# A change to a kernel

A Trainium2 kernel in Tile. Each change is traced through the code before it is run; then its result is given, and at the end why.

## The inputs

From the reference program:

~~~python
D_MODEL = 1024
BATCH = 1
SEQ = 512
DEPTH = 2
N_A = DEPTH // 2
N_B = DEPTH - N_A
HEAD_DIM = 64
MEM_LEN = 256
N_MEM_HEADS = 4
MEM_WIDTH = N_MEM_HEADS * HEAD_DIM
MIX_WIDTH = D_MODEL - MEM_WIDTH
CONV_CH = MIX_WIDTH
CONV_WIDTH = 31
N_FOX_HEADS = MIX_WIDTH // HEAD_DIM
D_FF = 2816
FFN_CONV_WIDTH = 3
BLOCK_Q = 128
RMS_EPS = 1e-6
LN_EPS = 1e-5
GRID_W = 64
CHUNK = 128
Q_BLOCK = 128
D_A = D_MODEL // 2
H_A = 8
HD_A = D_A // H_A
D_B = D_MODEL // 2
H_B = D_B // HEAD_DIM
KV_HEADS = 2
Q_PER_KV = H_B // KV_HEADS
D_KV = KV_HEADS * HEAD_DIM
ROPE_AXIS_DIM = HEAD_DIM // 2
ROPE_THETA = 10000.0
EPS = 1e-6
SPLITS = (D_A, D_A, D_A, D_B, D_KV, D_KV, D_B)
D_IN = sum(SPLITS)
D_MIX = D_A + D_B
_drawn_inputs = setup_inputs
def setup_inputs(seed=0):
    out = dict(first_inputs(seed))
    for name, value in second_inputs(seed + 1).items():
        if name != "x":
            out[name + "_2"] = value
    return out
def setup_inputs(seed=0):
    import zlib
    import numpy as np
    out = dict(_drawn_inputs(seed))
    spreads = {}
    factors = {'ln_b': 2.724, 'g_mem': 6.029, 'ln_a_b_2': 3.948, 'q_norm_g_2': 8.0, 'k_norm_g_2': 8.0}
    for name, (base, spread) in spreads.items():
        noise = np.random.default_rng([zlib.crc32(name.encode()), seed]).standard_normal(out[name].shape)
        drawn = base * np.exp(spread * noise) if base else spread * noise
        out[name] = __import__('jax').numpy.asarray(drawn.astype(out[name].dtype))
    for name, factor in factors.items():
        out[name] = (out[name] * factor).astype(out[name].dtype)
    return out
~~~

## The kernel

This version passes the check below. Parts that the changes do not touch are left out, as marked.

~~~python
from collections import deque
from contextlib import ExitStack
import concourse.bass as bass
import concourse.tile as tile
from concourse import mybir
from concourse._compat import with_exitstack
F32 = mybir.dt.float32
F32R = mybir.dt.float32r
I32 = mybir.dt.int32
AF = mybir.ActivationFunctionType
ALU = mybir.AluOpType
AX = mybir.AxisListType
ENG = mybir.EngineType
S = 512
D = 1024
KD = 8
MEM = 256
DFF = 2816
NP = DFF // 128
CH = 768
TAPS = 31
STEPS = 6
TAP0 = 4 * STEPS
NT = TAPS - TAP0
VW = S + 32
VAW = 256 + 12
RMS_EPS = 1e-6
LN_EPS = 1e-5
GROUPS = [list(range(0, 6)), list(range(6, 12)), list(range(12, 17)), list(range(17, 22))]
def ffn_steps():
    steps, todo = [], []
    for g, pairs in enumerate(GROUPS):
        for n, i in enumerate(pairs):
            steps.append(("pair", i))
            if n >= 1:
                steps += todo[:3]
                todo = todo[3:]
        steps += todo
        todo = [("down", g, m) for m in range(8)]
    return steps + todo
def weight_plan():
    plan = []
    def add(*names, cols=1024):
        plan.extend((n, cols) for n in names)
# ... lines 45 to 66 left out
    for l in range(2):
        add(f"bk{l}")
        add(*[f"bq{l}.{t}" for t in range(4)])
        add(*[f"bw{l}.{c}" for c in range(4)])
        add(f"bv{l}", f"bh{l}.0", f"bh{l}.1", f"bh{l}.2", f"ws{l}", f"bh{l}.3")
        add(*[f"bu{l}.{t}" for t in range(4)])
        add(*[f"bg{l}.{t}" for t in range(4)])
        add(*[f"bo{l}.{m}" for m in range(8)])
    offs, at = {}, 0
# ... lines 76 to 79 left out
PLAN, OFFS, WTOTAL = weight_plan()
ORDER = [n for n, _ in PLAN]
PCOLS = [
# ... lines 83 to 91 left out
PTOTAL = _at
OPB = 34
YB = 16
FOXS = (3,)
WRAW = 3
WLO = 3
WHI = 4
THB = 4
GF = 2
WARM = 16
VB = 3
SUBS = 4
@with_exitstack
def two_blocks_kernel(ctx: ExitStack, tc: tile.TileContext, xT, memT, wflat, params, ident_d, mask_d,
                      rope, sbrow, pgrow, out):
    nc = tc.nc
    V, A, G, T = nc.vector, nc.scalar, nc.gpsimd, nc.tensor
    gp = ctx.enter_context(tc.tile_pool(name="gp", bufs=1))
    pp = ctx.enter_context(tc.tile_pool(name="pp", bufs=1, space=bass.MemoryType.PSUM))
    def op(dt=F32R, n="op"):
        return gp.tile([128, 512], dt, tag="op", name=n, bufs=OPB)
    def ps(tag, bufs):
        return pp.tile([128, 512], F32, tag=tag, name=tag, bufs=bufs)
    def ps_mm():
        return ps("mm", 4)
    def ps_s():
        return ps("s", 2)
    def ps_t():
        return ps("t", 2)
    def small(shape, n, bufs=4):
        return gp.tile(shape, F32, tag=n, name=n, bufs=bufs)
    prm = gp.tile([128, PTOTAL], F32, name="prm")
    gmix = gp.tile([128, 16], F32, name="gmix")
    ident = gp.tile([128, 128], F32, name="ident")
    identr = gp.tile([128, 128], F32R, name="identr")
    maskr = gp.tile([128, 128], F32R, name="maskr")
    mraw = op(F32, "mraw")[:, :128]
    ones = gp.tile([128, 128], F32, name="ones")
    onesr = gp.tile([128, 128], F32R, name="onesr")
    gfp = gp.tile([128, 8], F32, name="gfp")
    qg8 = gp.tile([128, 2], F32, name="qg8")
    x = [gp.tile([128, S], F32, name=f"x{k}") for k in range(KD)]
    def P(name, i=0, w=1):
        if name == "g_mix":
            return gmix[:, i:i + w]
        o = POFF[name][0] + i
        return prm[:, o:o + w]
    def tt(o, a, b, f):
        V.tensor_tensor(out=o, in0=a, in1=b, op=f)
    def stt(o, a, s, b, f0, f1):
        V.scalar_tensor_tensor(out=o, in0=a, scalar=s, in1=b, op0=f0, op1=f1)
    def ts(o, a, s1, f0, s2=None, f1=None):
        if f1 is None:
            V.tensor_scalar(out=o, in0=a, scalar1=s1, scalar2=None, op0=f0)
        else:
            V.tensor_scalar(out=o, in0=a, scalar1=s1, scalar2=s2, op0=f0, op1=f1)
    def act(o, a, f, **k):
        A.activation(out=o, in_=a, func=f, **k)
    def f32(ap):
        return ap.bitcast(F32)
    def mm(o, l, r, start, stop):
        T.matmul(out=o, lhsT=l, rhs=r, start=start, stop=stop)
    def mm3(o, lh, ll, rh, rl, start, stop):
        mm(o, lh, rh, start, False)
        mm(o, lh, rl, False, False)
        mm(o, ll, rh, False, stop)
# ... lines 158 to 160 left out
    def later(n, fn):
        delayed.append((clock[0] + n, fn))
    def tick():
        clock[0] += 1
        while delayed and min(d[0] for d in delayed) <= clock[0]:
            i = min(range(len(delayed)), key=lambda j: delayed[j][0])
            delayed.pop(i)[1]()
        if back:
            back.popleft()()
    def flush():
        while delayed:
            i = min(range(len(delayed)), key=lambda j: delayed[j][0])
            delayed.pop(i)[1]()
    def drain():
        while back or delayed:
            tick()
    def run(gen, n=None):
        for _ in gen:
            tick()
            if n is not None:
                n -= 1
                if n == 0:
                    return False
        return True
    def chain(gens):
        for g in gens:
            yield from g
    def split(src, hi, lo, n=0):
        A.copy(hi, src)
        if n:
            later(n, lambda: tt(lo, src, f32(hi), ALU.subtract))
        else:
            tt(lo, src, f32(hi), ALU.subtract)
    def split_scaled(src, s, hi, lo, n=0):
        act(hi, src, AF.Copy, scale=s)
        if n:
            later(n, lambda: stt(lo, src, s, f32(hi), ALU.mult, ALU.subtract))
        else:
            stt(lo, src, s, f32(hi), ALU.mult, ALU.subtract)
    wat = {"dma": 0, "split": 0}
    raws, parts = {}, {}
    def wdma_to(i):
        while wat["dma"] <= min(i, len(ORDER) - 1):
            n = wat["dma"]
            off, c = OFFS[ORDER[n]]
            raws[n] = gp.tile([128, 1024], F32, tag="wraw", name="wraw", bufs=WRAW)
            nc.sync.dma_start(out=raws[n][:, :c], in_=wflat[off:off + 128 * c].rearrange("(p c) -> p c", p=128))
            wat["dma"] += 1
    def wsplit_to(i):
        while wat["split"] <= min(i, len(ORDER) - 1):
            n = wat["split"]
            wdma_to(n)
            if ORDER[n][:2] in ("cd", "ws"):
                return
            c = OFFS[ORDER[n]][1]
            raw = raws.pop(n)
            hi = gp.tile([128, 1024], F32R, tag="whi", name="whi", bufs=WHI)
            lo = gp.tile([128, 1024], F32R, tag="wlo", name="wlo", bufs=WLO)
# ... lines 219 to 222 left out
    def raw_weights(name):
        i = ORDER.index(name)
        assert wat["split"] == i
        wdma_to(i + 2)
        wat["split"] += 1
        return raws.pop(i)
    def weights(name):
        i = ORDER.index(name)
        wsplit_to(i)
        return i, parts.pop(i)
    def mt(name, ops, evac, ks=None, ahead=2):
        i, (hi, lo) = weights(name)
        o = ps_mm()
        n = len(ops)
        w = ops[0][0].shape[-1]
        for e, k in enumerate(ks or range(n)):
            c = slice(k * 128, (k + 1) * 128)
            mm3(o[:, :w], hi[:, c], lo[:, c], ops[k][0], ops[k][1], e == 0, e == n - 1)
            if e == 1:
                wsplit_to(i + ahead)
            yield
        evac(o)
    def mts(names, ops, evacs):
        ws = []
        for n in names:
            i, w = weights(n)
            ws.append(w)
        os = [ps_mm() for _ in names]
        for k in range(KD):
            c = slice(k * 128, (k + 1) * 128)
            for (hi, lo), o in zip(ws, os):
                mm3(o, hi[:, c], lo[:, c], ops[k][0], ops[k][1], k == 0, k == KD - 1)
            yield
        wsplit_to(i + 2)
        for e, o in zip(evacs, os):
            e(o)
    def token_major(names, ops, width, per, evac, ahead=2):
        nb = ops[0][0].shape[-1] // 128
        os = [ps_mm() for _ in range(nb)]
        for c, n in enumerate(names):
            i, (hi, lo) = weights(n)
            for kk in range(min(per, KD - c * per)):
                k = c * per + kk
                w = slice(kk * width, (kk + 1) * width)
                for t in range(nb):
                    b = slice(t * 128, (t + 1) * 128)
                    mm3(os[t][:, :width], ops[k][0][:, b], ops[k][1][:, b], hi[:, w], lo[:, w],
                        k == 0, k == KD - 1)
                    if kk == 0 and t == 1:
                        wsplit_to(i + ahead)
                    yield
        for t in range(nb):
            evac(t, os[t])
    def token_blocks(names, ops, width, per, evac):
        ws = []
        for n in names:
            i, w = weights(n)
            ws.append(w)
        for t in range(ops[0][0].shape[-1] // 128):
            o = ps_mm()
            b = slice(t * 128, (t + 1) * 128)
            for k in range(KD):
                hi, lo = ws[k // per]
                w = slice(k % per * width, (k % per + 1) * width)
                mm3(o[:, :width], ops[k][0][:, b], ops[k][1][:, b], hi[:, w], lo[:, w], k == 0, k == KD - 1)
                if k % 2:
                    yield
# ... lines 290 to 292 left out
    def colsum(srcs, rhs, w=1):
        nb = srcs[0].shape[-1] // 128
        o = ps_t()
        ov = o[:, :nb * len(srcs) * w].rearrange("p (b s w) -> p b s w", b=nb, w=w)
        for s, src in enumerate(srcs):
            for b in range(nb):
                mm(ov[:, b, s, :], src[:, b * 128:(b + 1) * 128], rhs, True, True)
        return ov
    def rsqrt(o, v):
        n = v.shape[-1]
        i = gp.tile([128, 40], I32, tag="rsi", name="rsi", bufs=1)[:, :n]
        t = gp.tile([128, 40], F32, tag="rst", name="rst", bufs=1)[:, :n]
        ts(i, v.bitcast(I32), 1, ALU.logical_shift_right)
        ts(o.bitcast(I32), i, -1.0, ALU.mult, float(0x5F3759DF), ALU.add)
        for _ in range(3):
            tt(t, o, o, ALU.mult)
            stt(t, t, -0.5, v, ALU.mult, ALU.mult)
            stt(o, t, 1.5, o, ALU.add, ALU.mult)
    def spread_a(r, w=128):
        nb = r.shape[1]
        R = gp.tile([128, 4, 128], F32, tag="spread", name="spread", bufs=1)
        V.tensor_copy(R[:, :nb, :].rearrange("p b (g w) -> p b g w", w=w),
                      r.unsqueeze(3).to_broadcast([128, nb, 128 // w, w]))
        return R, nb
    def spread_b(Rn, dst):
        R, nb = Rn
        o = ps_t()
        for b in range(nb):
            T.transpose(out=o[:, b * 128:(b + 1) * 128], in_=R[:, b, :], identity=ident)
        A.copy(dst, o[:, :nb * 128])
    def rb_tile():
        return gp.tile([128, S], F32, tag="rb", name="rb", bufs=1)
    class Sq:
        def __init__(self, n=S, tag="ss"):
            self.ss = gp.tile([128, n], F32, tag=tag, name=tag, bufs=1)
            self.n = n
            self.first = True
        def add(self, src, n=0, **k):
            if self.first:
                act(self.ss, src, AF.Square, **k)
                self.first = False
                return
            q = gp.tile([128, S], F32, tag="sq", name="sq", bufs=2)[:, :self.n]
            act(q, src, AF.Square, **k)
            if n:
                later(n, lambda: tt(self.ss, self.ss, q, ALU.add))
            else:
                tt(self.ss, self.ss, q, ALU.add)
    class Norm:
        def __init__(self, sq, d=D, eps=RMS_EPS):
            self.sq, self.d, self.eps = sq, d, eps
        def a(self):
            c = colsum([self.sq.ss], ones[:, 0:1])[:, :, 0, 0]
            n = c.shape[-1]
            v = small([128, 4], "var")
            self.r = small([128, 4], "rs4")
            ts(v[:, :n], c, 1.0 / self.d, ALU.mult, self.eps, ALU.add)
            rsqrt(self.r[:, :n], v[:, :n])
            self.R = spread_a(self.r[:, :n].unsqueeze(2))
        def b(self, dst=None):
            self.rb = rb_tile() if dst is None else dst
            spread_b(self.R, self.rb)
    def feed(k, gname, gi, sq=None, h=None, n=0):
        h = h or (op(), op())
        split_scaled(x[k], P(gname, gi + k), h[0], h[1], n)
        if sq is not None:
            sq.add(x[k], n)
        return h
    def residual(hs, sq, gname, gi):
        def done(m, o):
            tt(x[m], x[m], o, ALU.add)
            hs.append(feed(m, gname, gi, sq, None, 1))
        return done
    HALVES = ((slice(0, 64), slice(64, 128)), (slice(64, 128), slice(0, 64)))
    def stack_hi(src, tiles, dup):
        for hh, (r, o) in enumerate(HALVES):
            t = tiles[2 * hh] if dup else tiles[hh]
            A.copy(t[r], src[r])
            if dup:
                A.copy(t[o], src[r])
    def stack_lo(src, tiles, dup):
        for hh, (r, o) in enumerate(HALVES):
            if dup:
                h, l = tiles[2 * hh], tiles[2 * hh + 1]
                tt(l[r], src[r], f32(h[r]), ALU.subtract)
                A.copy(l[o], f32(l[r]))
            else:
                t = tiles[hh]
                tt(t[o], src[r], f32(t[r]), ALU.subtract)
    class Pair:
        def __init__(self, wp, nks, value, mask, sink):
            self.wp, self.nks, self.value, self.mask, self.sink = wp, nks, value, mask, sink
            self.nj = nks[-1] // 128
            self.scale = None
        def begin(self):
            self.sums = small([128, 8], "sums", 3)
            self.p = [[None] * 4 for _ in range(2)]
            self.t, self.turned = [None] * 2, [None] * 2
        def scores(self, hh, i):
            nk = self.nks[i]
            self.s = ps_s()
            q = slice(i * 128, (i + 1) * 128)
            terms = self.terms[hh]
            for a, (st, mv) in enumerate(terms):
                mm(self.s[:, :nk], st[:, q], mv[:, :nk], a == 0, a == len(terms) - 1 and not self.mask)
            if self.mask:
                mm(self.s[:, nk - 128:nk], identr, maskr, False, True)
        def maxima(self, hh, i):
            self.nm = small([128, 1], "nmx")
            V.reduce_max(out=self.nm, in_=self.s[:, :self.nks[i]], axis=AX.X, negate=True)
            if self.scale:
                tt(self.nm, self.nm, self.scale(hh, i), ALU.mult)
        def exps(self, hh, i):
            nk = self.nks[i]
            p = self.wp.tile([128, nk], F32, tag=f"p{i}", name=f"p{i}", bufs=3)
            self.p[hh][i] = p
            c = 4 * hh + i
            act(p, self.s[:, :nk], AF.Exp, bias=self.nm, scale=self.scale(hh, i) if self.scale else 1.0,
                accum_out=self.sums[:, c:c + 1])
        def first(self, j):
            return next(i for i, nk in enumerate(self.nks) if nk > j * 128)
        def turn(self, hh, j):
            i0 = self.first(j)
            self.t[hh] = ps_t()
            for i in range(i0, 4):
                T.transpose(out=self.t[hh][:, (i - i0) * 128:(i - i0 + 1) * 128],
                            in_=self.p[hh][i][:, j * 128:(j + 1) * 128], identity=ident)
        def turn_out(self, hh, j):
            w = (4 - self.first(j)) * 128
            th = self.wp.tile([128, S], F32, tag="th", name="th", bufs=THB)[:, :w]
            if hh == 0:
                A.copy(th, self.t[hh][:, :w])
            else:
                V.tensor_copy(th, self.t[hh][:, :w])
            self.turned[hh] = th
        def product(self, j):
            if j == 0:
                self.o = ps_mm()
            v = self.value(j)
            i0 = self.first(j) * 128
            for hh, (r, _) in enumerate(HALVES):
                mm(self.o[r, i0:], v[:, r], self.turned[hh], j == 0, j == self.nj - 1)
        def sums_a(self):
            ri = small([128, 8], "rinv", 2)
            V.reciprocal(out=ri, in_=self.sums)
            self.R = spread_a(ri.rearrange("p (h b) -> p b h", h=2), 64)
        def sums_b(self):
            self.rb = self.wp.tile([128, S], F32, tag="arb", name="arb", bufs=1)
            spread_b(self.R, self.rb)
        def finish(self):
            on = self.wp.tile([128, S], F32, tag="on", name="on", bufs=1)
            tt(on, self.o, self.rb, ALU.mult)
            self.sink(on)
    def attention(pairs, fill):
        for n in range(len(pairs) + 1):
            a = pairs[n] if n < len(pairs) else None
            b = pairs[n - 1] if n else None
            if a:
                a.begin()
# ... lines 452 to 477 left out
    def mem_attention(wp, qs, ks, vs, outs, qd_tile):
        pairs = []
        for t in range(2):
            def value(j, t=t):
                c = slice(j * 256 + t * 128, j * 256 + (t + 1) * 128)
                return vs[:, c]
            def sink(on, t=t):
                outs[t] = (op(), op())
                split(on, outs[t][0], outs[t][1], 1)
            p = Pair(wp, [256] * 4, value, False, sink)
            def prep(p=p, t=t):
                qd = [qd_tile() for _ in range(4)]
                stack_hi(qs[t], qd, True)
                stack_lo(qs[t], qd, True)
                p.terms = [[(qd[2 * hh + a], ks[t][:, hh * 256:(hh + 1) * 256]) for a in range(2)]
                           for hh in range(2)]
# ... lines 494 to 497 left out
    wp0 = ln0.enter_context(tc.tile_pool(name="l0", bufs=1, reuse_waits="tile"))
    dp = ln0.enter_context(tc.tile_pool(name="dram", bufs=1, space=bass.MemoryType.DRAM))
    part = ExitStack()
    wp = part.enter_context(tc.tile_pool(name="l0a", bufs=1, reuse_waits="tile"))
# ... lines 502 to 506 left out
    wdma_to(1)
    for k in range(3, KD):
        nc.sync.dma_start(out=x[k], in_=xT[k * 128:(k + 1) * 128, :])
    nc.sync.dma_start(out=prm, in_=params)
# ... lines 511 to 523 left out
    mrb = wp0.tile([128, MEM], F32, name="mrb")
    def mem_feed(c):
        hi, lo = op(), op()
        for a in range(2):
            cs = slice(a * MEM, (a + 1) * MEM)
            m_sq.add(mem_raw[c][:, cs])
            split_scaled(mem_raw[c][:, cs], P("g_mem", 2 * c + a), hi[:, cs], lo[:, cs])
            mem_ops.append((hi[:, cs], lo[:, cs]))
# ... lines 532 to 536 left out
    def load(i):
        raws4[i] = wp0.tile([128, 4, VW - 4], F32, tag="vr", name="vr", bufs=3)
        for r in range(4):
            nc.gpsimd.dma_start(out=raws4[i][32 * r:32 * r + 32, :, :],
                                in_=parked[i].rearrange("(g c) n -> c g n", g=4)[:, :, r:r + VW - 4])
    def conv(i):
        w = raw_weights(f"cd.{i}")
        o = ps_mm()
        for t in range(STEPS):
            for g in range(4):
# ... lines 547 to 556 left out
    def last_taps(i, v):
        def tap(n):
            if n == 0:
                vc.append(op(F32, "vc"))
            y = vc[i]
            src, w = v[:, TAP0 + n:TAP0 + n + S], P("w_dw_a", i * NT + n)
            if n == 0:
                act(y, src, AF.Identity, scale=w, bias=P("b_dw_a", i))
            else:
                stt(y, src, w, y, ALU.mult, ALU.add)
        taps.extend([lambda n=n: tap(n) for n in range(NT)])
    centre = {}
    vq = Sq()
    def centre_c():
        centre["c"] = colsum([vc[0]], ones[:, 0:1])[:, :, 0, 0]
    def centre_a():
        mu = small([128, 4], "mu")
        ts(mu, centre["c"], 1.0 / 128, ALU.mult)
        centre["R"] = spread_a(mu.unsqueeze(2))
    def centre_b():
        centre["b"] = op(F32, "mub")
        spread_b(centre["R"], centre["b"])
    def centred(i):
        tt(vc[i], vc[i], centre["b"], ALU.subtract)
        if i == 0:
            moments(0)
    def moments(i):
        vq.add(vc[i])
        if i:
            tt(vs, vs if i > 1 else vc[0], vc[i], ALU.add)
    def gated(i, oa, og):
        v = wp0.tile([128, VW], F32, tag="v", name="v", bufs=VB)
        V.memset(v[:, :30], 0.0)
        V.memset(v[:, S + 30:], 0.0)
        g = wp0.tile([128, S], F32, tag="gg", name="gg", bufs=1)
        tt(g, og, norm.rb, ALU.mult)
        act(g, g, AF.Sigmoid, bias=P("b_glu", 6 + i))
        tt(v[:, 30:S + 30], oa, norm.rb, ALU.mult)
        stt(v[:, 30:S + 30], v[:, 30:S + 30], P("b_glu", i), g, ALU.add, ALU.mult)
        d = dp.tile([128, VW], F32, tag="vd", name="vd", bufs=6)
# ... lines 597 to 599 left out
        if i < 3:
            load(i)
    h, hold = [], [ps_mm(), ps_mm()]
    with tc.manual_schedule():
        warm = op(F32, "warm").bitcast(mybir.dt.bfloat16)[:, :S]
        V.memset(warm, 0.0)
        A.copy(small([128, 1], "ov"), warm[:, :1])
        o = ps_t()
        for _ in range(WARM):
# ... lines 609 to 613 left out
        wsplit_to(1)
        ws = [weights(n)[1] for n in ("ga.0", "gg.0")]
        order = [(0, 0), (0, 1), (1, 0), (0, 2), (1, 1)]
        for k in range(3, KD):
            order += [(0, k), (1, k - 1)]
        done = 0
        for m, k in order + [(1, KD - 1)]:
            c = slice(k * 128, (k + 1) * 128)
            mm3(hold[m], ws[m][0][:, c], ws[m][1][:, c], h[k][0], h[k][1], k == 0, k == KD - 1)
            if (m, k) in ((0, 6), (0, 7)):
                wsplit_to(k - 4)
            if m == 0:
                if k + 3 < KD:
                    h.append(feed(k + 3, "g_mix", 0))
                if k > 2:
                    for _ in range(2):
                        if done < KD:
                            sq.add(x[done])
                            done += 1
# ... lines 633 to 636 left out
        tt(gfp, P("g_final", 0, 8), P("pre_g", 0, 8), ALU.mult)
        ts(qg8, P("qn", 0, 2), 0.125, ALU.mult)
        wsplit_to(3)
    pause = [lambda: None] * 5
# ... lines 641 to 650 left out
    def gate(i):
        pair = []
        yield from mt(f"ga.{i}", h, pair.append)
        yield from mt(f"gg.{i}", h, pair.append)
        gated(i, *pair)
    with tc.manual_schedule():
        run(gate(1))
        run(gate(2))
    memk = [[], []]
    memv = [op(F32, "memv") for _ in range(2)]
    def mem_key(l):
        def evac(o):
            kf = wp0.tile([128, MEM], F32, tag="mkf", name="mkf", bufs=2)
            tt(kf, o[:, :MEM], mrb, ALU.mult)
            kt = op()
            memk[l].append(kt)
            t = [kt[:, :MEM], kt[:, MEM:]]
            later(28 * l, lambda: stack_hi(kf, t, False))
            later(28 * l + 1, lambda: stack_lo(kf, t, False))
        return evac
    def mem_value(l, ahead=2):
        def evac(t, o):
            cs = slice(t * 256, (t + 1) * 256)
            act(memv[l][:, cs], o[:, :256], AF.Copy, scale=m_norm.r[:, t:t + 1])
        return token_major([f"mv{l}.{c}" for c in range(2)], mem_ops, 256, 4, evac, ahead)
    def queries(to, alloc, nm):
        def evac(o):
            q = alloc()
            stt(q, o, 0.125, nm.rb, ALU.mult, ALU.mult)
            to.append(q)
        return evac
    qs = []
    to_q = queries(qs, lambda: wp0.tile([128, S], F32, tag="qm", name="qm", bufs=2), norm)
# ... lines 684 to 692 left out
    def fill(n, s):
        if n == 0 and s == 4:
            pairs[1].prep()
        if taps:
            taps.popleft()()
        run(gates, GF)
    attention(pairs, fill)
    for _ in gates:
# ... lines 701 to 704 left out
    with tc.manual_schedule():
        for i in range(6):
            if 1 <= i < 4:
                load(i + 2)
            if i == 5:
                drain()
                first = ORDER.index("mk1.0")
                back.extend([lambda: wsplit_to(first), lambda: wsplit_to(first + 1)])
                act(small([128, 1], "ov"), ones[:, :1], AF.Silu)
            run(conv(i))
        moments(5)
        keys = chain([mt(f"mk1.{t}", mem_ops, mem_key(1), None, 0) for t in range(2)])
        run(keys, 8)
        c = colsum([vs, vq.ss], ones[:, 0:1])[:, :, :, 0]
        dm, var, r = (small([128, 4], n) for n in ("mu", "var", "rs4"))
        ts(dm, c[:, :, 0], 1.0 / CH, ALU.mult)
        R = spread_a(dm.unsqueeze(2))
        ts(var, c[:, :, 1], 1.0 / CH, ALU.mult)
        m2 = small([128, 4], "m2", 1)
        tt(m2, dm, dm, ALU.mult)
        tt(var, var, m2, ALU.subtract)
        ts(var, var, 0.0, ALU.max, LN_EPS, ALU.add)
        rsqrt(r, var)
        dmb = op(F32, "dmb")
        spread_b(R, dmb)
        R = spread_a(r.unsqueeze(2))
        for i in range(SUBS):
            G.tensor_tensor(out=vc[i], in0=vc[i], in1=dmb, op=ALU.subtract)
        wsplit_to(first + 3)
        run(keys, 8)
# ... lines 735 to 740 left out
        def normed(i):
            if i >= SUBS:
                tt(vc[i], vc[i], dmb, ALU.subtract)
            stt(vc[i], vc[i], P("ln_g", i), lnb, ALU.mult, ALU.mult)
            act(vc[i], vc[i], AF.Silu, bias=P("ln_b", i))
            hl = op(), op()
            A.copy(hl[0], vc[i])
            mixed.append(hl)
        def normed_lo(i):
            hl = mixed[2 + i]
            tt(hl[1], vc[i], f32(hl[0]), ALU.subtract)
        wsplit_to(first + 4)
        normed(0)
# ... lines 754 to 768 left out
    def ffn(l, h, sq, done):
        with tc.tile_pool(name=f"ffn{l}", bufs=1, reuse_waits="tile") as wp:
            norm = Norm(sq)
            ops = {}
            ys = {}
            def half(i, hf, o):
                wn = ("ug", "uv")[hf]
                w = POFF["w_dw_f"][0] + (l * 44 + hf * NP + i) * 3
                u = wp.tile([128, S], F32, tag=wn, name=wn, bufs=2)
                y = wp.tile([128, S], F32, tag="y" + wn, name="y" + wn, bufs=2)
                tt(u, o, norm.rb, ALU.mult)
                act(y, u, AF.Copy, scale=prm[:, w + 2:w + 3])
                ys[i, hf] = y
                def taps():
                    stt(y[:, 1:], u[:, :S - 1], prm[:, w + 1:w + 2], y[:, 1:], ALU.mult, ALU.add)
                    stt(y[:, 2:], u[:, :S - 2], prm[:, w:w + 1], y[:, 2:], ALU.mult, ALU.add)
                    if hf == 0:
                        act(y, y, AF.Silu, bias=P("b_dw_f", l * 44 + i))
                        return
                    stt(y, y, P("b_dw_f", l * 44 + NP + i), ys[i, 0], ALU.add, ALU.mult)
                    ops[i] = [wp.tile([128, S], F32R, tag="yop", name="yop", bufs=YB) for _ in range(2)]
                    split(y, ops[i][0], ops[i][1], 1)
                later(2, taps)
            for step in ffn_steps():
                if step[0] == "down":
                    g, m = step[1:]
                    last = g == len(GROUPS) - 1
                    if last and m == 0:
                        flush()
                    run(mt(f"dn{l}.{g}.{m}", [ops[i] for i in GROUPS[g]],
                           lambda o: done(m, o) if last else tt(x[m], x[m], o, ALU.add)))
                    continue
                i = step[1]
                gate = mt(f"ug{l}.{i}", h, lambda o: half(i, 0, o))
                val = mt(f"uv{l}.{i}", h, lambda o: half(i, 1, o))
                if i == 0:
# ... lines 805 to 810 left out
                    half(i, 0, hold[0])
                else:
                    run(gate)
                run(val)
# ... lines 815 to 818 left out
    with tc.tile_pool(name="l1", bufs=1, reuse_waits="tile") as wp:
        norm = Norm(sq1)
        qs, hold = [], []
        to_q = queries(qs, lambda: wp.tile([128, S], F32, tag="qm", name="qm", bufs=2), norm)
# ... lines 823 to 830 left out
        Q = []
        to_Q = queries(Q, lambda: op(F32, "qf"), norm)
        def last_query():
            for k, _ in enumerate(mt("q.5", h, to_Q)):
                feed(k, "g_kv", 0, None, h[k], 1)
                yield
        qgen = chain([mt(f"q.{t}", h, to_Q) for t in range(5)] + [last_query()])
        def qd_tile():
            return wp.tile([128, S], F32R, tag="qd", name="qd", bufs=6)
# ... lines 840 to 842 left out
        def fill(n, s):
            if n == 0 and s == 4:
                pairs[1].prep()
            run(qgen, 2)
# ... lines 847 to 849 left out
        y = wp.tile([128, S], F32, tag="th", name="fy", bufs=THB)
        e = wp.tile([128, S], F32, tag="th", name="fe", bufs=THB)
        u = wp.tile([128, S], F32, tag="th", name="fu", bufs=THB)
        cum = wp.tile([128, S], F32, tag="th", name="fc", bufs=THB)
        ch = wp.tile([128, S], F32R, tag="p3", name="ch", bufs=3)
        st = wp.tile([128, S], F32, name="st")
        kx = [wp.tile([128, S], F32R, name=f"kx{i}") for i in range(4)]
        fr = gp.tile([128, 4, 128], F32, tag="spread", name="spread", bufs=1)
        V.memset(fr, 0.0)
        def gates():
            o = ps_t()
            for b in range(4):
                T.transpose(out=o[:, b * 128:(b + 1) * 128], in_=fr[:, b, :], identity=ident)
            ts(y, o, P("b_f"), ALU.add)
            stt(e, y, -1.0, y, ALU.mult, ALU.min)
            act(e, e, AF.Exp)
        def logs():
            ts(u, e, 1.0, ALU.add)
            stt(e, u, -1.0, e, ALU.add, ALU.subtract)
            act(u, u, AF.Ln)
        def sums():
            tt(u, u, e, ALU.subtract)
            stt(y, y, 0.0, u, ALU.min, ALU.subtract)
            V.memset(e, 1.0)
            V.tensor_tensor_scan(out=cum, data0=e, data1=y, initial=0.0, op0=ALU.mult, op1=ALU.add)
            A.copy(ch, cum)
            tt(cum, cum, f32(ch), ALU.subtract)
        def rows():
            for n, o in (("fq", st), ("fk", y)):
                ts(o, f32(ch), P(n, 1), ALU.mult, P(n, 0), ALU.add)
                stt(o, cum, P(n, 2), o, ALU.mult, ALU.add)
            for i, t in enumerate(kx):
                r = HALVES[i % 2][1]
                A.copy(t[r], y[r])
        val = [[None] * 2 for _ in range(3)]
        def value(c):
            def evac(t, o):
                if t % 2 == 0:
                    val[c][t // 2] = op(F32, "val")
                cs = slice((t % 2) * 256, (t % 2) * 256 + 256)
                act(val[c][t // 2][:, cs], o[:, :256], AF.Copy, scale=norm.r[:, t:t + 1])
                if c == 0:
                    ts(fr[:, t, :].rearrange("p (g w) -> p g w", w=16)[:, :, :12],
                       o[:, 256:VAW].unsqueeze(1).to_broadcast([128, 8, 12]), norm.r[:, t:t + 1], ALU.mult)
            return evac
# ... lines 895 to 900 left out
        K = []
        def key(o):
            kf = wp.tile([128, S], F32, tag="qm", name="kf", bufs=2)
            tt(kf, o, norm.rb, ALU.mult)
            K.append(kf)
# ... lines 906 to 910 left out
        def fox(p):
            def value(j):
                c = (j % 2) * 256 + (p % 2) * 128
                return val[p // 2][j // 2][:, c:c + 128]
            def sink(on):
                mixed.append((op(), op()))
                split(on, *mixed[-1], 1)
            pair = Pair(wp, [128, 256, 384, 512], value, True, sink)
            def prep():
                ks = [wp.tile([128, S], F32R, tag="ks", name="ks", bufs=4) for _ in range(2)]
# ... lines 921 to 932 left out
                for hh, (r, o) in enumerate(HALVES):
                    l = qd[2 * hh + 1]
                    tt(l[r], Q[p][r], f32(qd[2 * hh][r]), ALU.subtract)
                    G.tensor_scalar(out=l[o], in0=st[o], scalar1=P("onehot", 2 * p + hh)[o], scalar2=1.0,
                                    op0=ALU.mult, op1=ALU.mult)
# ... lines 938 to 942 left out
        for _ in pairs[0].prep():
# ... lines 944 to 949 left out
        def fill(n, s):
            p = n + 1
            if s == 0 and p < 6:
                nexts[p] = pairs[p].prep()
            if run(kgen, 2 if s in FOXS and n < 5 else 1):
                if n >= 5 and len(outk) < 6:
                    outk.append(next(ogen))
                tick()
            if p in nexts:
                next(nexts[p], None)
# ... lines 960 to 965 left out
    def final(m, o):
        tt(x[m], x[m], o, ALU.add)
        hl = (op(), op())
        split_scaled(x[m], gfp[:, m:m + 1], hl[0], hl[1], 1)
        sq1.add(x[m], 1)
        sq2.add(x[m], 2, scale=P("g_final", m))
        h.append(hl)
    ffn(1, hs, sq, final)
    class NormTwo:
        def a(self):
            c = colsum([sq1.ss, sq2.ss], ones[:, 0:1])[:, :, :, 0]
            v = small([128, 4], "var")
            rf = small([128, 4], "rs4")
            ts(v, c[:, :, 0], 1.0 / D, ALU.mult, RMS_EPS, ALU.add)
            rsqrt(rf, v)
            v = small([128, 4], "var")
            r = small([128, 4], "rs4")
            ts(v, c[:, :, 1], 1.0 / D, ALU.mult)
            tt(v, v, rf, ALU.mult)
            tt(v, v, rf, ALU.mult)
            ts(v, v, RMS_EPS, ALU.add)
            rsqrt(r, v)
            tt(r, r, rf, ALU.mult)
            self.r, self.rf = r, rf
            self.R = spread_a(r.unsqueeze(2))
        def b(self):
            self.rb = rb_tile()
            spread_b(self.R, self.rb)
            self.R = spread_a(self.rf.unsqueeze(2))
        def c(self):
            self.rbf = wp.tile([128, S], F32, name="rbf")
            spread_b(self.R, self.rbf)
    for l in range(2):
        with tc.tile_pool(name=f"b{l}", bufs=1, reuse_waits="tile") as wp:
            def work(tag, bufs=1, dt=F32):
                return wp.tile([128, S], dt, tag=tag, name=tag, bufs=bufs)
            cos, sin = work("cos"), work("sin")
            sbt = wp.tile([128, 4, 128], F32, name="sbt")
            nc.sync.dma_start(out=cos, in_=rope[:, :S])
            nc.sync.dma_start(out=sin, in_=rope[:, S:])
            nc.sync.dma_start(out=sbt, in_=sbrow[l].rearrange("p (t i) -> p t i", t=4))
            norm = NormTwo() if l == 0 else Norm(sq1)
            sqs, Qs, kd = [], [], []
            kraw = []
            def turned(qg, dst, dup):
                d = {}
                def s0():
                    d["sw"] = work("sw", 2)
                    V.stream_shuffle(out=d["sw"], in_=qg, mask=[(j + 16) % 32 for j in range(32)])
                def s1():
                    tt(qg, qg, cos, ALU.mult)
                    tt(d["sw"], d["sw"], sin, ALU.mult)
                def s2():
                    tt(qg, qg, d["sw"], ALU.add)
                    d["t"] = [op() for _ in range(4 if dup else 2)]
                    dst.append(d["t"])
                    stack_hi(qg, d["t"], dup)
                def s3():
                    stack_lo(qg, d["t"], dup)
                return [s0, s1, s2, s3]
            def squares(o):
                q = op(F32, "rsq")
                act(q, o, AF.Square)
                sqs.append(q)
            def key(o):
                raw = op(F32, "raw")
                act(raw, o, AF.Copy, scale=P("kn", l))
                squares(o)
                kraw.append(raw)
            def query(o):
                raw = op(F32, "raw")
                act(raw, o, AF.Copy, scale=qg8[:, l:l + 1])
                squares(o)
                back.extend(turned(raw, Qs, False))
            if l == 0:
# ... lines 1041 to 1043 left out
                for t in range(4):
# ... lines 1045 to 1047 left out
                    if t == 1:
                        norm.c()
            else:
                gen = mts([f"bk{l}", f"bq{l}.0", f"bq{l}.1"], h, [key, query, query])
                for k in range(KD + 1):
                    if k < KD:
                        update(k)
                    if k:
# ... lines 1056 to 1061 left out
                run(mt(f"bq{l}.3", h, query))
            fac = small([128, 4, 10], "fac", 1)
            fr = small([128, 4, 10], "fr", 1)
            def head_norms():
                c = colsum(sqs, P("sel", 0, 2), 2)
                r2 = small([128, 4], "r2", 1)
                tt(r2, norm.r, norm.r, ALU.mult)
                ts(fac, c.rearrange("p b s w -> p b (s w)"), 1.0 / 64, ALU.mult)
                tt(fac, fac, r2.unsqueeze(2).to_broadcast([128, 4, 10]), ALU.mult)
                ts(fac, fac, RMS_EPS, ALU.add)
                rsqrt(fr.rearrange("p b s -> p (b s)"), fac.rearrange("p b s -> p (b s)"))
                tt(fac, fr, norm.r.unsqueeze(2).to_broadcast([128, 4, 10]), ALU.mult)
            def key_scale():
                R = spread_a(fac[:, :, 0:2], 64)
                f = work("sw", 2)
                def s1():
                    spread_b(R, f)
                def s2():
                    tt(kraw[0], kraw[0], f, ALU.mult)
                return [s1, s2] + turned(kraw[0], kd, True)
            va = []
            mv4 = small([128, 4, 2], "mv4", 1)
            rv4 = small([128, 4], "rv4", 1)
            rs4 = small([128, 4], "rn4", 1)
            def gate_value(t, o):
                v = wp.tile([128, S], F32, tag=f"p{t}", name="va", bufs=3)
                va.append(v)
                act(v, o, AF.Copy, scale=norm.r[:, t:t + 1])
                def stats():
                    bs = small([128, 6], "bs")
                    V.bn_stats(out=bs, in_=v)
                    V.bn_aggr(out=mv4[:, t, :], in_=bs)
                back.append(stats)
            def gate_scale():
                ts(rv4, mv4[:, :, 1], RMS_EPS, ALU.add)
                rsqrt(rs4, rv4)
            def gate_norm(t):
                ts(va[t], va[t], mv4[:, t, 0:1], ALU.subtract, rs4[:, t:t + 1], ALU.mult)
            gen = token_major([f"bw{l}.{c}" for c in range(4)], h, 512, 2, gate_value)
            run(gen, 3)
# ... lines 1102 to 1107 left out
            def attn_value(o):
                vt = work("vt")
                tt(vt, o, norm.rb, ALU.mult)
                def turn():
                    o = ps_t()
                    for b in range(4):
                        T.transpose(out=o[:, b * 128:(b + 1) * 128], in_=vt[:, b * 128:(b + 1) * 128], identity=ident)
                    vv.append(op(F32, "vv"))
                    A.copy(vv[0], o)
                later(2, turn)
            run(mt(f"bv{l}", h, attn_value))
            gb = []
            def gate_b(o):
                g = op(F32, "gate")
                tt(g, o, norm.rb, ALU.mult)
                act(g, g, AF.Silu)
                gb.append(g)
            z = []
            def spatial():
                w = raw_weights(f"ws{l}")
                o = ps_mm()
                ov = o.rearrange("p (t i) -> p t i", t=4)
                for t in range(4):
                    for e, r in enumerate(HALVES[0]):
                        c = (2 * t + e) * 128
                        mm(ov[r, t, :], ones[:, :64], w[:, c:c + 128], True, True)
                for t in range(4):
                    stt(sbt[:, t, :], ov[:, t, :], P("lnb2", 4 * l + t), sbt[:, t, :], ALU.mult, ALU.add)
                yield
                for t in range(4):
                    z.append(op(F32, "z"))
                    o = ps_mm()
                    for cc in range(4):
                        for e, r in enumerate(HALVES[0]):
# ... lines 1142 to 1157 left out
            def gate_u(t):
                def evac(o):
                    u = work("u")
                    tt(u, o, norm.rb, ALU.mult)
                    tt(z[t], z[t], u, ALU.mult)
                return evac
            def gate_a(t):
                def evac(o):
                    g = work(f"g{t}") if t > 1 else work(("cos", "sin")[t])
                    tt(g, o, norm.rb, ALU.mult)
                    ga.append(g)
                return evac
            def finish_a(t):
                act(ga[t], ga[t], AF.Silu)
                tt(z[t], z[t], ga[t], ALU.mult)
                ya[t] = (op(), op())
                split(z[t], ya[t][0], ya[t][1], 1)
            pairs = []
            for t in range(4):
                def value(j):
                    cs = slice(j * 128, (j + 1) * 128)
                    return vv[0][:, cs]
                def sink(on, t=t):
                    tt(on, on, gb[t], ALU.mult)
                    yb[t] = (op(), op())
                    split(on, yb[t][0], yb[t][1], 1)
# ... lines 1184 to 1186 left out
                pairs.append(p)
            jobs = chain([mt(f"bu{l}.{t}", h, gate_u(t)) for t in range(4)]
                         + [mt(f"bg{l}.{t}", h, gate_a(t)) for t in range(4)])
            if l == 0:
                for k in range(KD):
                    back.append(lambda k=k: stt(x[k], x[k], P("g_final", k), norm.rbf, ALU.mult, ALU.mult))
            def fill(n, s):
                if run(jobs, 2):
                    tick()
                if n == 4 and s < 4:
                    if s == 0:
                        run(jobs)
                    finish_a(s)
            attention(pairs, fill)
            drain()
            kin = [4, 5, 6, 0, 1, 2, 3, 7]
            ops = ya + yb
            if l == 0:
                sq, sq1 = Sq(), Sq()
                og, h = [], []
                def out_tile(m):
                    def evac(o):
                        g = op(F32, "og")
                        sq.add(o, 1)
                        act(g, o, AF.Copy, scale=P("post_g", m))
                        og.append(g)
                    return evac
                for m in range(8):
                    run(mt(f"bo0.{m}", ops, out_tile(m), kin))
                flush()
                post = Norm(sq)
                post.a()
                post.b()
                def update(k):
                    tt(og[k], og[k], post.rb, ALU.mult)
                    tt(x[k], x[k], og[k], ALU.add)
                    h.append((op(), op()))
                    act(h[k][0], x[k], AF.Copy, scale=P("pre_g", 8 + k))
                def update_lo(k):
                    stt(h[k][1], x[k], P("pre_g", 8 + k), f32(h[k][0]), ALU.mult, ALU.subtract)
                    sq1.add(x[k])
                continue
            pg = [op(F32, "pg") for _ in range(2)]
            for hf in range(2):
                nc.sync.dma_start(out=pg[hf], in_=pgrow[:, hf * 512:(hf + 1) * 512])
            xt = [op(F32, "xt") for _ in range(8)]
            for t in range(4):
                for hf in range(2):
                    o = ps_t()
                    for k in range(4):
                        T.transpose(out=o[:, k * 128:(k + 1) * 128], in_=x[4 * hf + k][:, t * 128:(t + 1) * 128],
                                    identity=ident)
                    A.copy(xt[2 * t + hf], o)
            og = [[None] * 2 for _ in range(4)]
            osq = small([128, 8], "osq", 1)
            def out_half(hf, t, o):
                c = 2 * t + hf
                j = gp.tile([128, S], F32, tag="sq", name="sq", bufs=2)
                act(j, o, AF.Square, accum_out=osq[:, c:c + 1])
                og[t][hf] = op(F32, "og")
                tt(og[t][hf], o, pg[hf], ALU.mult)
            def out_rows(t):
                v, r = small([128, 1], "ov"), small([128, 1], "or")
                tt(v, osq[:, 2 * t:2 * t + 1], osq[:, 2 * t + 1:2 * t + 2], ALU.add)
                ts(v, v, 1.0 / D, ALU.mult, RMS_EPS, ALU.add)
                rsqrt(r, v)
                for hf in range(2):
                    g = og[t][hf]
                    stt(g, g, r, xt[2 * t + hf], ALU.mult, ALU.add)
                    nc.sync.dma_start(out=out[t * 128:(t + 1) * 128, hf * 512:(hf + 1) * 512], in_=g)
            ops = [ops[k] for k in kin]
            run(token_major([f"bo1.{c}" for c in range(4)], ops, 512, 2, lambda t, o: out_half(0, t, o)))
            ws = []
            for c in range(4):
                i = ORDER.index(f"bo1.{4 + c}")
                if i in parts:
                    hi, lo = parts.pop(i)
                    ws += [(hi[:, k * 512:(k + 1) * 512], lo[:, k * 512:(k + 1) * 512]) for k in range(2)]
                    continue
                wdma_to(i)
                raw = raws.pop(i)
                wdma_to(i + 2)
                for kk in range(2):
                    hl = op(), op()
                    split(raw[:, kk * 512:(kk + 1) * 512], hl[0], hl[1])
                    ws.append(hl)
            for t in range(4):
                b = slice(t * 128, (t + 1) * 128)
                o = ps_mm()
                for k in range(KD):
                    mm3(o, ops[k][0][:, b], ops[k][1][:, b], ws[k][0], ws[k][1], k == 0, k == KD - 1)
                out_half(1, t, o)
                out_rows(t)
def _layout(inputs):
    import numpy as np
    a = {k: np.asarray(v) for k, v in inputs.items()}
    def ktile(w):
        k, m = w.shape
        return w.reshape(k // 128, 128, m).transpose(1, 0, 2).reshape(128, -1)
    c = {}
    wm = a["w_mem_kv"]
    for l in range(2):
        for t in range(2):
            c[f"mk{l}.{t}"] = ktile(wm[l][:, t * 128:(t + 1) * 128])
            c[f"mv{l}.{t}"] = ktile(wm[l][t * 512:(t + 1) * 512, 256:])
    wa = a["w_in_a"][0]
    for i in range(6):
        c[f"ga.{i}"] = ktile(wa[:, i * 128:(i + 1) * 128])
        c[f"gg.{i}"] = ktile(wa[:, CH + i * 128:CH + (i + 1) * 128])
    wd = a["w_dw_a"][0, :TAP0].reshape(STEPS, 4, 6, 4, 32)
    diag = np.arange(32)
    for i in range(6):
        t = np.zeros((4, 32, STEPS, 4, 32), wa.dtype)
        t[:, diag, :, :, diag] = wd[:, :, i].transpose(3, 1, 0, 2)
        c[f"cd.{i}"] = t.reshape(128, 128 * STEPS)
    wb = a["w_in_b"][0]
    for t in range(2):
        c[f"qm0.{t}"] = ktile(wa[:, 2 * CH + t * 128:2 * CH + (t + 1) * 128])
        c[f"qm1.{t}"] = ktile(wb[:, CH + t * 128:CH + (t + 1) * 128])
    wk = a["w_kvf"]
    for t in range(6):
        c[f"q.{t}"] = ktile(wb[:, t * 128:(t + 1) * 128])
        c[f"k.{t}"] = ktile(wk[:, t * 128:(t + 1) * 128])
    wv = wk[:, CH:2 * CH]
    va = np.concatenate([wv[:, :256], wk[:, 2 * CH:]], axis=1)
    for i in range(3):
        c[f"va.{i}"] = ktile(va[i * 384:(i + 1) * 384])
    for i in range(2):
        c[f"vb.{i}"] = ktile(wv[i * 512:(i + 1) * 512, 256:512])
        c[f"vc.{i}"] = ktile(wv[i * 512:(i + 1) * 512, 512:])
    for l in range(2):
        wo = a["w_out"][l]
        wo = np.concatenate([wo[CH:], wo[:CH]], axis=0)
        for m in range(8):
            c[f"o{l}.{m}"] = ktile(wo[:, m * 128:(m + 1) * 128])
        wu, wd = a["w_up"][l], a["w_down"][l]
        for i in range(NP):
            c[f"ug{l}.{i}"] = ktile(wu[:, i * 128:(i + 1) * 128])
# ... lines 1325 to 1330 left out
    for l in range(2):
# ... lines 1332 to 1336 left out
        for t in range(4):
            s = slice(t * 128, (t + 1) * 128)
            c[f"bq{l}.{t}"], c[f"bg{l}.{t}"] = ktile(q[:, s]), ktile(ga[:, s])
            c[f"bh{l}.{t}"], c[f"bu{l}.{t}"] = ktile(gb[:, s]), ktile(u[:, s])
            c[f"bw{l}.{t}"] = ktile(va[t * 256:(t + 1) * 256])
        c[f"ws{l}"] = a["spatial_w_2"][l].transpose(2, 0, 1).reshape(128, 1024)
        wo = a["w_out_2"][l]
        wo = np.concatenate([wo[:512], wo[512:][perm]], axis=0)
        if l == 0:
            for m in range(8):
                c[f"bo0.{m}"] = ktile(wo[:, m * 128:(m + 1) * 128])
        else:
            wo = wo.reshape(8, 128, D)[[4, 5, 6, 0, 1, 2, 3, 7]].reshape(D, D)
            for m in range(8):
                q, hf = m % 4, m // 4
                c[f"bo1.{m}"] = ktile(wo[q * 256:(q + 1) * 256, hf * 512:(hf + 1) * 512])
    wflat = np.concatenate([c[n].reshape(-1) for n, _ in PLAN])
    def cols(v):
        return v.reshape(-1, 128).T
# ... lines 1356 to 1362 left out
    p["b_f"] = np.tile(np.concatenate([a["b_f"], np.zeros(4, f)]), 8)[:, None]
    p["fq"] = np.tile(np.repeat(np.array([[1, 0, 0], [1, 0, 0], [0, 1, 0], [0, 0, 1]], f), 16, axis=0), (2, 1))
    p["fk"] = np.tile(np.repeat(np.array([[0, -1, 0], [0, 0, -1], [1, 0, 0], [1, 0, 0]], f), 16, axis=0), (2, 1))
# ... lines 1366 to 1388 left out
def kernel(**inputs):
# ... lines 1390 to 1396 left out
    for name, v in _layout(inputs).items():
        v = _np.ascontiguousarray(v)
        arrays[f"in_{name}_dram"] = v
        args.append(nc.dram_tensor(f"in_{name}_dram", v.shape, _mybir.dt.from_np(v.dtype), kind="ExternalInput").ap())
    args.append(nc.dram_tensor("out_0_dram", (S, D), _mybir.dt.float32, kind="ExternalOutput").ap())
    with _tile.TileContext(nc) as tc:
        two_blocks_kernel(tc, *args)
    r = _run(nc, [arrays], core_ids=[0])
    return _np.ascontiguousarray(r.results[0]["out_0_dram"])[None]
~~~

## The check

Each version is built for the chip and then run in the instruction-level simulator with its race detector on. The run must end, and the outputs must be finite and agree with the reference within bounds. A version can fail by a data race, a semaphore race, a deadlock, NaN or inf, wrong values, a read of memory that it has not written, or a refusal by the build. The simulator fills memory that was never written with NaN and refuses most reads of bytes that still belong to an earlier tile. Tile gives a tile its slot at its first write; tiles of one tag take their slots in the order in which the code first writes them, while other ready work may be reordered; a deadlock over slots is found when the kernel is built.

## Change 1, to the kernel above

~~~diff
--- before.py
+++ after.py
@@ -1229,6 +1229,7 @@
             pg = [op(F32, "pg") for _ in range(2)]
             for hf in range(2):
                 nc.sync.dma_start(out=pg[hf], in_=pgrow[:, hf * 512:(hf + 1) * 512])
+                ts(pg[hf], pg[hf], -1.0 / 8192, ALU.mult)
             xt = [op(F32, "xt") for _ in range(8)]
             for t in range(4):
                 for hf in range(2):
@@ -1243,13 +1244,18 @@
                 c = 2 * t + hf
                 j = gp.tile([128, S], F32, tag="sq", name="sq", bufs=2)
                 act(j, o, AF.Square, accum_out=osq[:, c:c + 1])
-                og[t][hf] = op(F32, "og")
+                og[t][hf] = work("sw", 2) if hf else op(F32, "og")
                 tt(og[t][hf], o, pg[hf], ALU.mult)
             def out_rows(t):
-                v, r = small([128, 1], "ov"), small([128, 1], "or")
-                tt(v, osq[:, 2 * t:2 * t + 1], osq[:, 2 * t + 1:2 * t + 2], ALU.add)
-                ts(v, v, 1.0 / D, ALU.mult, RMS_EPS, ALU.add)
-                rsqrt(r, v)
+                r, q = small([128, 1], "or"), small([128, 1], "oq")
+                v = osq[:, 2 * t + 1:2 * t + 2]
+                ts(v, v, 1.0 / D, ALU.mult, osq[:, 2 * t:2 * t + 1], ALU.add)
+                i = small([128, 1], "ov").bitcast(I32)
+                ts(i, v.bitcast(I32), 1, ALU.logical_shift_right)
+                ts(r.bitcast(I32), i, -1.0, ALU.mult, float(0x5F3759DF), ALU.add)
+                for c in (3.0, 12.0, 768.0):
+                    ts(q, r, r, ALU.mult, v, ALU.mult)
+                    ts(r, q, c, ALU.subtract, r, ALU.mult)
                 for hf in range(2):
                     g = og[t][hf]
                     stt(g, g, r, xt[2 * t + hf], ALU.mult, ALU.add)
@@ -1271,12 +1277,15 @@
                     split(raw[:, kk * 512:(kk + 1) * 512], hl[0], hl[1])
                     ws.append(hl)
             for t in range(4):
-                b = slice(t * 128, (t + 1) * 128)
-                o = ps_mm()
-                for k in range(KD):
-                    mm3(o, ops[k][0][:, b], ops[k][1][:, b], ws[k][0], ws[k][1], k == 0, k == KD - 1)
-                out_half(1, t, o)
-                out_rows(t)
+                ts(osq[:, 2 * t:2 * t + 1], osq[:, 2 * t:2 * t + 1], 1.0 / D, ALU.mult, RMS_EPS, ALU.add)
+            with tc.manual_schedule():
+                for t in range(4):
+                    b = slice(t * 128, (t + 1) * 128)
+                    o = ps_mm()
+                    for k in range(KD):
+                        mm3(o, ops[k][0][:, b], ops[k][1][:, b], ws[k][0], ws[k][1], k == 0, k == KD - 1)
+                    out_half(1, t, o)
+                    out_rows(t)
 def _layout(inputs):
     import numpy as np
     a = {k: np.asarray(v) for k, v in inputs.items()}
~~~

### Trace

1. Hunks in order.
 - Hunk 1: after each load of `pg[hf]` (tag "op", [128,512] F32), VectorE multiplies it in place by -1/8192.
 - Hunk 2a: `og[t][1]` moves from tag "op" (34 slots) to `work("sw", 2)` of pool "b1". `og[t][0]` stays in "op".
 - Hunk 2b: `out_rows` drops the sum, the scale and `rsqrt`. It works on column 2t+1 of `osq`, tiles "or", "oq" (new tag, [128,1], 4 slots) and "ov" seen as I32.
 - Hunk 3: four `ts` over the even columns of `osq`, then the last matmul loop placed in `tc.manual_schedule()`.

2. Is the variance the same? Before: (osq[2t] + osq[2t+1])/D + eps. Now the new loop leaves osq[2t]/D + eps in the even column. Then `ts(v, v, 1.0 / D, ALU.mult, osq[:, 2 * t:2 * t + 1], ALU.add)` gives osq[2t+1]/D + osq[2t]/D + eps. For t = 0 the columns are 0 and 1, for t = 2 they are 4 and 5, for t = 3 they are 6 and 7. Eps enters once and each column is scaled once. The values agree up to rounding.

3. Are the columns written before they are read? `out_half(0, t, o)` has c = 2t and is called by the `evac` of `token_major`, whose `run` ends before the new `ts` loop. That gives columns 0, 2, 4, 6. `out_half(1, t, o)` writes c = 2t+1 and comes just before `out_rows(t)`. The ScalarE to VectorE dependency through `osq` is one between accesses that Tile records, so a semaphore follows. Nothing writes column 2t after its scaling, and nothing writes column 2t+1 after the first `ts` of `out_rows(t)`.

4. Do the constants of the iteration match -1/8192? Let y be the Newton value, y' = 0.5·y·(3 − v·y²).
 - Trip 1, c = 3: q = v·y0², r = (v·y0² − 3)·y0 = −2·y1.
 - Trip 2, c = 12: q = 4·v·y1², r = 4(v·y1² − 3)·(−2·y1) = −8·(−2·y2) = 16·y2.
 - Trip 3, c = 768: q = 256·v·y2², r = 256(v·y2² − 3)·16·y2 = 4096·(−2·y3) = −8192·y3.
 `tt(og[t][hf], o, pg[hf], ALU.mult)` carries −1/8192, so `stt(g, g, r, xt..., mult, add)` gives o·pg·y3 + xt. 8192 is a power of two, so the scaling rounds nothing. Three trips from the same seed equal the three of `rsqrt`. Sign and magnitude are right.

5. Is the factor applied to both halves, and only once? The `ts` is inside `for hf in range(2)`, so pg[0] and pg[1] are each scaled once. The only readers of `pg` printed are the `tt` in `out_half`, traced later. The DMA write precedes the in-place `ts`, a RAW and WAW that Tile tracks. The Square activation reads `o`, not `og`, so the variance is not scaled by it.

6. Legality of `ts(q, r, r, ALU.mult, v, ALU.mult)`: two [P,1] pointer scalars, both F32. The Trainium skill (VectorE: DVE Perf Modes) asks that two such scalars share a dtype, which holds. All start on partition 0, so no quadrants differ. `ts(r, q, c, ALU.subtract, r, ALU.mult)` overwrites its own scalar. The row has one element, read before its result can be written, so the old r is what multiplies. The order is (q − c)·r as step 4 assumed.

7. Same-engine neighbours: each small op reads what the preceding one wrote. The same skill page warns that DRAIN does not make a read-after-write through a pointer scalar safe. Can the manual block lose the semaphore? The block is used above for work of this sort: the head of the kernel has `ts(qg8...)`, and `rsqrt(r, var)` with `spread_a` runs inside one, with chains of dependent VectorE ops. None of those lines writes a wait, yet the chains need them. Tile generates waits from recorded accesses; the block fixes order. The chain here is of the same sort.

8. Integer seed: `i = small([128, 1], "ov").bitcast(I32)` is first written by the shift `ts`, then read. `r.bitcast(I32)` is the first write of r. The forms (`v.bitcast(I32)` on a slice, bitcast on a tile from `small`) are those `rsqrt` took with `v` and `r`. The multiply by -1.0 and the add of 0x5F3759DF are unchanged.

9. Slots of "sw". Earlier users are `d["sw"]` in `turned` and `f` in `key_scale`, all finished through `back` and `drain()` before `out_half` is defined. `work` binds `wp` of pool "b1", still open. New takers: t=0 slot A, t=1 slot B, t=2 needs A. A's last reader is the output DMA of t=0, issued on sync after `stt` of t=0, which waits on nothing later. t=3 needs B, freed by the DMA of t=1 in the same way. No cycle. Shape [128,512] F32 equals the tag's.

10. Does t=2 overwrite a tile whose DMA is still reading? The slot passes only after the release, which depends on every accessor, the DMA among them. The DMA completion semaphore covers it.

11. "op" demand: four fewer tiles than before (`og[t][1]`), with `og[t][0]` in the first half as before. The splits of `raw` come before the manual block in the code and are not moved. No "op" tile is first written inside the block.

12. PSUM in the block: `ps_mm` has 4 slots. The four tiles of `token_major` are read by Square and `tt`, all traced before. Trip t takes one, frees it after Square and `tt`. TensorE for t+1 goes to another bank. ScalarE and VectorE both read `o`; per the Trainium skill (PSUM — Partial Sum Buffer) two reads of one bank at once collide too. Tile serialises two engines on one bank within a tensor, and this pair existed before. Accumulation: start only at k = 0, stop at k = 7, unchanged.

13. Per-engine order in the block for t=0: TensorE 24 matmuls; ScalarE Square; VectorE `tt`, then `ts` chain, `stt` twice; sync two DMAs. Every wait points backward in this order, `j` ("sq", 2 slots) included: its only accessor is the ScalarE write. Inputs `ws`, `ops`, `xt`, `pg` are all written before the block. No cycle of waits.

14. Space: "oq" adds four small slots, a few hundred bytes at most; the total cannot be formed since lines are left out. "sw" gains no bytes.

15. Weighing: algebra, columns, slots and orders all close. The riskiest new access is the reuse of "sw" by `og[2][1]` while the DMA of `og[0][1]` may be in flight; the `nc.sync.dma_start(out=out[...], in_=g)` being an accessor of that tile before release closes it. The remaining doubt is the ordered block and the small growth in SBUF. The forecast is a pass.

Verdict before the run: it passes the check (chance of passing: 88 in 100).

### Result

The version deadlocked.

~~~text
DeadlockException: Deadlock detected!
Tile op_13578 (needed by I-13580, InstTensorTensor from kernel.py::140) is waiting for a slot of tag 'op' (without tag= or offset=, a tile's tag is its name) of pool 'gp' (bufs=34); all of that tag's slots are held by og_13555, og_13559, og_13563, og_13567, op_12782, op_12783, op_12997, op_12998, op_13211, op_13212, op_13279, op_13280, op_13309, op_13310, op_13331, op_13332, op_13353, op_13354, op_13362, op_13363, op_13569, op_13570, op_13573, op_13574, op_13577, pg_13367, xt_13372, xt_13373, xt_13374, xt_13375, xt_13376, xt_13377, xt_13378, xt_13379.
If the tiles on a line above must be live at the same time, raise bufs= for their tag or give some of them another tag.
  line 1411, in kernel: with _tile.TileContext(nc) as tc:
~~~

## Trying a fix

The split of `raw` needs `op_13578`, the low half of `ws[6]`, for subtraction I-13580. The 34 holders are 16 tiles of `ops`, 8 `xt`, 4 `og[t][0]`, `pg[1]` and 5 split tiles. Chunks 6 and 7 of `bo1` likely need 8 split tiles, so 37 are wanted at once. Outside a block, four "mm" banks let every t run k = 0 to 3 early, releasing `ops[0..3]`. The added `with tc.manual_schedule():` puts all of t = 0 first; its k = 6 matmul needs `ws[6]`, and no `ops` tile ends before t = 3. A repair must free at least three slots. Tags p0 to p3 of pool b1 have three [128, S] slots each, idle after `drain()`; moving `og[t][0]` there frees four and keeps the block.

~~~diff
--- before.py
+++ after.py
@@ -1245,5 +1245,5 @@
                 j = gp.tile([128, S], F32, tag="sq", name="sq", bufs=2)
                 act(j, o, AF.Square, accum_out=osq[:, c:c + 1])
-                og[t][hf] = work("sw", 2) if hf else op(F32, "og")
+                og[t][hf] = work("sw", 2) if hf else work(f"p{t}", 3)
                 tt(og[t][hf], o, pg[hf], ALU.mult)
             def out_rows(t):
~~~

The peak of "op" becomes 16 + 8 + 1 + 8 = 33 of 34, so all splits can be written before the first ordered matmul needs them. Each p tag takes one more tile of the size and count that `va` already gave it, so no bytes are added. Its older tiles are last read by spatial work or attention, which wait on nothing here. The remaining risks are a left-out use of those tags and a later fault in the ordered block, both small. Chance of passing: 87 in 100.

The patched version passed the check.

The run bears out the count: with four tiles fewer, "op" fits and the ordered block builds. It does not test the account of the unordered loop, and the patched version was not run on a chip. The patch cures the fault for the check and gives up no part of the change. "A repair must free at least three slots" is too strong: dropping the block is likely another repair, at the cost of its fixed order. That the p tags are idle rested partly on left-out lines.

## Why change 1 failed

The deciding rule is the check's: a tile gets its slot at its first write, and a slot passes on only after the last use of the tile that holds it. Tiles of one tag are first written in code order, but other ready work may be reordered unless a block fixes its order.

What likely protected these lines before the change is that reordering. The kernel above wants as many slots at its peak, yet the four accumulations could advance side by side, one per "mm" slot, and let early operand tiles go. Under the block, the frees all lie behind a matmul that waits for them.

On a chip. The build stops while the instructions are being ordered, so no program exists and nothing reaches a chip.

The trace in hindsight. Step 11 went wrong. It took the fall by four as relief for tag "op" and never totalled the tag. That the splits of `raw` come before the block in the code is true, but it does not give them slots. The four `og[t][1]` tiles that it took out are first written only after a trip's last matmul, so they do not lower the peak before trip 0 ends. Step 13 then closed with "No cycle of waits", after it had listed `ws` among the inputs "all written before the block". The last `ws` tiles could be written only if slots came free, and the frees lay inside the block. Step 15 repeated the error when it said that "slots and orders all close".

Step 7 had the deciding fact, "the block fixes order", but used it only for semaphores. Totalling the tag against `OPB = 34` shows that it does not fit. Asking what lets the same total pass in the unordered loop leads to the four PSUM tiles and, as the likely answer, to the interleaving that the block forbids. The algebra of steps 2 to 5 holds: the patched version keeps it and passes.

To carry over. When a loop is put under `tc.manual_schedule()`, total the live tiles of each tag it reads or writes, those written just before it included, and check that they fit without any release that only a reordering of the loop's trips could give.
